# A change to a kernel

A Trainium2 kernel in Tile. Each change is traced through the code before it is run; then its result is given, and at the end why.

## The inputs

From the reference program:

~~~python
D_MODEL = 1024
BATCH = 1
SEQ = 1024
DEPTH = 1
HEAD_DIM = 64
ATTN_HEADS = 8
ATTN_WIDTH = ATTN_HEADS * HEAD_DIM
ROPE_DIM = HEAD_DIM // 4
ROPE_THETA = 500000.0
DILATED_PATTERNS = ((128, 1), (512, 4), (2048, 16))
HG_HEADS = 4
HG_EXPAND = 128
HG_VDIM = 128
HG_KDIM = HG_HEADS * HG_EXPAND
HG_WIDTH = HG_HEADS * HG_VDIM
HG_CHUNK = 64
MIX_WIDTH = ATTN_WIDTH + HG_WIDTH
IN_SIZES = (ATTN_WIDTH, ATTN_WIDTH, ATTN_WIDTH, HG_KDIM, HG_KDIM, HG_WIDTH, HG_WIDTH)
IN_COLS = sum(IN_SIZES)
D_FF = 2816
EPS = 1e-6
NEG_INF = -1e30
kernel_name = 'hymba_longnet_hgrn2_macaron_block'
_drawn_inputs = setup_inputs
def setup_inputs(seed: int = 0) -> dict:
    key = jax.random.key(seed)
    ks = jax.random.split(key, 20)
    f32 = jnp.float32
    def nrm(k, shape, fan_in):
        return jax.random.normal(k, shape, f32) * (fan_in ** -0.5)
    def gain(k, shape):
        return 1.0 + 0.02 * jax.random.normal(k, shape, f32)
    return {
        'x': jax.random.normal(ks[0], (BATCH, SEQ, D_MODEL), f32),
        'ffn1_norm': gain(ks[1], (DEPTH, D_MODEL)),
        'ffn1_w1': nrm(ks[2], (DEPTH, D_MODEL, D_FF), D_MODEL),
        'ffn1_w3': nrm(ks[3], (DEPTH, D_MODEL, D_FF), D_MODEL),
        'ffn1_w2': nrm(ks[4], (DEPTH, D_FF, D_MODEL), D_FF),
        'mix_norm': gain(ks[5], (DEPTH, D_MODEL)),
        'w_in': nrm(ks[6], (DEPTH, D_MODEL, IN_COLS), D_MODEL),
        'q_norm': gain(ks[7], (DEPTH, HEAD_DIM)),
        'k_norm': gain(ks[8], (DEPTH, HEAD_DIM)),
        'hg_lb_logits': 0.1 * jax.random.normal(ks[9], (DEPTH + 1, HG_KDIM), f32),
        'hg_out_norm': gain(ks[10], (DEPTH, HG_VDIM)),
        'w_out': nrm(ks[11], (DEPTH, MIX_WIDTH, D_MODEL), MIX_WIDTH),
        'ffn2_norm': gain(ks[12], (DEPTH, D_MODEL)),
        'ffn2_w1': nrm(ks[13], (DEPTH, D_MODEL, D_FF), D_MODEL),
        'ffn2_w3': nrm(ks[14], (DEPTH, D_MODEL, D_FF), D_MODEL),
        'ffn2_w2': nrm(ks[15], (DEPTH, D_FF, D_MODEL), D_FF),
    }
def setup_inputs(seed=0):
    import zlib
    import numpy as np
    out = dict(_drawn_inputs(seed))
    spreads = {}
    factors = {'ffn1_norm': 5.018,
     'mix_norm': 3.17,
     'q_norm': 8.0,
     'k_norm': 8.0,
     'hg_out_norm': 6.46,
     'ffn2_norm': 7.812}
    for name, (base, spread) in spreads.items():
        noise = np.random.default_rng([zlib.crc32(name.encode()), seed]).standard_normal(out[name].shape)
        drawn = base * np.exp(spread * noise) if base else spread * noise
        out[name] = __import__('jax').numpy.asarray(drawn.astype(out[name].dtype))
    for name, factor in factors.items():
        out[name] = (out[name] * factor).astype(out[name].dtype)
    return out
~~~

## The kernel

This version passes the check below. Lines that stand in the diff are not repeated here, as marked.

~~~python
from contextlib import ExitStack
import numpy as np
import concourse.bass as bass
import concourse.tile as tile
from concourse import mybir
from concourse.masks import make_identity
from concourse._compat import with_exitstack
F32 = mybir.dt.float32
F32R = mybir.dt.float32r
I32 = mybir.dt.int32
BF16 = mybir.dt.bfloat16
AF = mybir.ActivationFunctionType
ALU = mybir.AluOpType
AX = mybir.AxisListType
PSUM = bass.MemoryType.PSUM
DRAM = bass.MemoryType.DRAM
P = 128
S = 1024
D = 1024
FF = 2816
NT = S // P
KT = D // P
FT = FF // P
HD = 64
# ... lines 25 to 30 stand in the diff
EPS = 1e-6
BIG = 1e30
PATTERNS = ((128, 1), (512, 4), (2048, 16))
@with_exitstack
def hymba_kernel(ctx: ExitStack, tc: tile.TileContext, a, out, stop=None):
    nc = tc.nc
    mm = nc.tensor.matmul
    cst = ctx.enter_context(tc.tile_pool(name="cst", bufs=1))
    ident = cst.tile([P, P], F32, name="ident")
    make_identity(nc, ident)
    nhalf = cst.tile([P, 8], F32, name="nhalf")
    nc.vector.memset(nhalf, -0.5)
    eps_t = cst.tile([P, 1], F32, name="eps_t")
    nc.vector.memset(eps_t, EPS)
    dram = ctx.enter_context(tc.tile_pool(name="dram", bufs=1, space=DRAM))
    xs = [[dram.tile([P, D], F32, name=f"xs{i}_{t}") for t in range(NT)] for i in range(2)]
    gd = [[[dram.tile([P, 512], F32, name=f"gd{i}_{f}_{j}") for j in range(2)] for f in range(FT)] for i in range(2)]
    def pool(name, bufs=1, st=ctx, **kw):
        return st.enter_context(tc.tile_pool(name=name, bufs=bufs, reuse_waits="tile", **kw))
    def split(rhi, rlo, src, eng=None):
        nc.scalar.copy(rhi, src)
# ... lines 52 to 58 stand in the diff
        ms = wk.tile([P, 1], F32, tag="ms", name=f"ms{t}", bufs=2)
# ... lines 60 to 66 stand in the diff
        res = []
        for g in range(2):
            pt = ps.tile([P, 4, P], F32, tag=tag, name=f"pt{t}_{g}", bufs=bufs)
            for k in range(4):
                nc.tensor.transpose(pt[:, k, :], xn[:, (4 * g + k) * P:(4 * g + k + 1) * P], ident)
            res.append(pt)
        return res
    def load_gain(name, wk):
        g = wk.tile([P, D], F32, tag="gain", name=f"gain_{name}")
        nc.scalar.dma_start(g, a[name])
        return g
    def token_side(t, xn, cb, wk, ps, tag, bufs):
        s = t % 4
        def unit(c, j):
            return cb[:, s, 2 * c + j, :]
        def val(c, j):
            return unit(c, j).bitcast(F32)
        def tmp(n):
            return wk.tile([P, 512], F32, tag="tmp", name=f"{n}_{t}", bufs=4)
        p1, p2 = [flat(p) for p in transposed(t, xn, ps, tag, bufs)]
        if t < 4:
            split(unit(0, 0), unit(0, 1), p1)
            split(unit(1, 0), unit(1, 1), p2)
            return
        t1, t2, t3, t4 = (tmp(f"t{i}") for i in range(4))
        nc.vector.tensor_sub(t1, p1, val(0, 0))
        nc.gpsimd.tensor_sub(t1, t1, val(0, 1))
        x12 = t3
        nc.scalar.copy(x12, p1)
        nc.vector.tensor_sub(t3, p2, x12)
        split(unit(2, 0), unit(2, 1), p2)
        nc.vector.tensor_sub(t2, p2, t1)
        split(unit(5, 0), unit(5, 1), t3, nc.gpsimd)
        split(unit(3, 0), unit(3, 1), t1, nc.gpsimd)
        split(unit(4, 0), unit(4, 1), t2)
# ... lines 102 to 116 stand in the diff
            for k in range(4):
                ks = slice(k * P, k * P + P)
# ... lines 119 to 125 stand in the diff
                nc.scalar.activation(res, ap, AF.Silu)
                gates[fp, r, c] = res
# ... lines 128 to 138 stand in the diff
            first[fp, wi] = bank, c1
            return a12, bank
        def early2(fp, wi, a12, bank):
            product(bank, parts(a12), 1, False)
            out(fp, wi, 0, 0, flat(bank), half(f"u{fp}", "u", 2) if wi == 0 else None)
        def late(fp, wi, a12=None):
            load(fp, wi, 1)
            bank, c1 = first.pop((fp, wi))
            (a11, _12), (a21, a22) = raws.pop((fp, wi, 0)), raws.pop((fp, wi, 1))
            s1, s2, s3, s4 = (wc.tile([P, 512], F32, tag="s", name=f"s{j}", bufs=4) for j in range(4))
            nc.gpsimd.tensor_add(s1, a21, a22)
# ... lines 150 to 157 stand in the diff
            if a12 is not None:
                early2(fp, wi, *a12)
            product(bb, parts(s3), 5, False)
            nc.vector.tensor_add(u3, flat(bb), c1)
            product(bc, parts(s1), 3, True)
            nc.vector.tensor_add(u3, flat(bc), u3)
            out(fp, wi, 1, 1, u3, u3)
            product(bb, parts(a22), 6, False)
            nc.vector.tensor_add(c1, flat(bb), c1)
            out(fp, wi, 1, 0, c1, c1)
# ... lines 168 to 226 stand in the diff
        g2 = load_gain("mix_norm", wk)
        def done1(t, py):
            x_t = wk.tile([P, D], F32, tag="xo", name=f"xo{t}", bufs=4)
            nc.scalar.dma_start(x_t, a["x"][t])
            for hf in range(2):
# ... lines 232 to 247 stand in the diff
    nc.vector.tensor_scalar(gn[:, 0:2, :], gn[:, 0:2, :], -(HD ** -0.5), None, op0=ALU.mult)
    rope = mp.tile([P, NT, 2, 16], F32, name="rope")
    nc.scalar.dma_start(rope, a["rope"])
    maskn = mp.tile([P, S], F32, name="maskn")
    nc.scalar.dma_start(maskn, a["maskn"])
    tril = mp.tile([P, P], I32, name="tril")
    nc.scalar.dma_start(tril, a["tril"])
    ones = mp.tile([P, P], F32, name="ones")
    nc.vector.memset(ones, 1.0)
    won = mp.tile([P, 1], F32, name="won")
    nc.scalar.dma_start(won, a["hg_out_norm"])
    lg = mp.tile([P, 2, HG], F32, name="lg")
    nc.scalar.dma_start(lg, a["hg_lb"])
    lb = mp.tile([P, 2, HG], F32, name="lb")
    lm = mp.tile([P, HG], F32, name="lm")
    nc.vector.tensor_tensor(lm, lg[:, 0, :], lg[:, 1, :], op=ALU.max)
    for i in range(2):
        nc.vector.tensor_sub(lg[:, i, :], lg[:, i, :], lm)
    nc.scalar.activation(lg, lg, AF.Exp)
    nc.vector.tensor_add(lm, lg[:, 0, :], lg[:, 1, :])
# ... lines 268 to 276 stand in the diff
            nc.gpsimd.memset(b, 0.0)
        fst = hp.tile([P, S], F32, name="fst", bufs=1)
        nc.gpsimd.memset(fst, 0.0)
        zero = hp.tile([P, P], F32, name="zero", bufs=1)
        nc.gpsimd.memset(zero, 0.0)
        def project(j):
            u = [ps.tile([P, 512], F32, tag="pj", name=f"pj{j}_{h}", bufs=3) for h in range(2)]
            w = []
            for c in range(2):
                raw = ww.tile([P, 4, P], F32, tag="raw", name=f"hraw{j}_{c}", bufs=3)
                nc.sync.dma_start(raw, a["w_hg"][j, :, 4 * c:4 * c + 4, :])
                w.append(ww.tile([P, 2, 4, P], F32R, tag="w", name=f"hw{j}_{c}", bufs=4))
                split(w[c][:, 0], w[c][:, 1], raw)
            for h in range(2):
                for k in range(KT):
                    for wj, r in ((0, hH), (0, hL), (1, hH)):
# ... lines 293 to 330 stand in the diff
            kt = hp.tile([P, NT, P], F32, tag="kt", name=f"kt{h}")
            for src, dst in ((vt, v), (ke, kt)):
                for g in range(2):
                    pt = ps.tile([P, 4, P], F32, tag="m", name=f"hpt{h}_{g}", bufs=3)
                    for k in range(4):
                        c = 4 * g + k
                        nc.tensor.transpose(pt[:, k, :], src[:, c * P:(c + 1) * P], ident)
                    nc.scalar.copy(dst[:, 4 * g:4 * g + 4, :], pt)
            ug = project(4 * h + 3)
            for c in range(2):
                nc.scalar.activation(mixR[:, h, c * 512:c * 512 + 512], ug[c], AF.Silu)
            state = zero
            for half in range(2):
                R = ps.tile([P, 4, P], F32, tag="R", name=f"R{h}_{half}")
                for q in range(4):
                    t = 4 * half + q
                    tsl = slice(t * P, (t + 1) * P)
                    am = attm[nat % 3]
                    nat += 1
                    pa = ps.tile([P, P], F32, tag="m", name=f"pa{h}_{t}", bufs=3)
                    mm(pa, kd[:, tsl], qd[:, tsl], start=True, stop=True)
                    nc.vector.copy_predicated(am, tril, pa)
                    mm(R[:, q, :], v[:, t, :], am, start=True, stop=False, skip_group_check=True)
                    for c in range(2):
                        n = 2 * t + c
                        csl = slice(n * CH, n * CH + CH)
                        rows = slice(c * CH, c * CH + CH)
                        mm(R[:, q, c * CH:c * CH + CH], state, qd[:, csl], start=False, stop=(c == 1),
                           skip_group_check=True)
                        if n < NCH - 1:
                            pu = ps.tile([P, P], F32, tag="m", name=f"pu{h}_{n}", bufs=3)
                            mm(pu, kt[rows, t, :], v[rows, t, :], start=True, stop=True)
                            ns = hp.tile([P, P], F32, tag="st", name=f"st{h}_{n}", bufs=3)
                            nc.vector.scalar_tensor_tensor(ns, state, fl[:, n:n + 1], pu, op0=ALU.mult, op1=ALU.add)
                            state = ns
                sq = hp.tile([P, 512], F32, tag="sq", name=f"sq{h}_{half}", bufs=1)
                nc.scalar.activation(sq, R, AF.Square)
                pss = ps.tile([P, 512], F32, tag="m", name=f"pss{h}_{half}", bufs=3)
                mm(pss, ones, sq, start=True, stop=True)
                rs = hp.tile([P, 512], F32, tag="rs", name=f"rs{h}_{half}", bufs=1)
                nc.scalar.activation(rs, pss, AF.Sqrt, scale=1.0 / P, bias=eps_t)
                nc.vector.reciprocal(rs, rs)
                nc.vector.tensor_mul(rs, R.rearrange("p a b -> p (a b)"), rs)
# ... lines 374 to 380 stand in the diff
            for k in range(0, KT, 2):
                raw = ww.tile([P, 2, 384], F32, tag="raw", name=f"araw{pr}_{k}", bufs=3)
                nc.sync.dma_start(raw, a["w_at"][pr, :, k:k + 2, :])
                w = ww.tile([P, 2, 2, 384], F32R, tag="w", name=f"aw{pr}_{k}", bufs=4)
                split(w[:, 0], w[:, 1], raw)
                wt[pr, k], wt[pr, k + 1] = w[:, :, 0, :], w[:, :, 1, :]
        def stage_a(pr, t):
            tsl = slice(t * P, (t + 1) * P)
            pj = ps.tile([P, 384], F32, tag="pj", name=f"apj{pr}_{t}", bufs=2)
            n = 0
            for k in range(KT):
                w = wt[pr, k]
                for l, j in ((hH, 0), (hH, 1), (hL, 0)):
                    mm(pj, l[:, k, tsl], w[:, j, :], start=(n == 0), stop=(n == 3 * KT - 1))
                    n += 1
                if k < KT - 1:
                    yield
            if t % 4 == 0:
                kk = ap.tile([P, 2, 2, 512], F32R, tag="kk", name=f"kk{pr}_{t}", bufs=3)
                V = ap.tile([P, 4, 2, HD + 1], F32, tag="V", name=f"V{pr}_{t}", bufs=3)
                nc.gpsimd.memset(V[:, :, :, HD:HD + 1], 1.0)
                kv[pr, t // 4] = kk, V
            V = kv[pr, t // 4][1]
            sq = ap.tile([P, 256], F32, tag="sq", name=f"asq{pr}_{t}")
            nc.scalar.activation(sq, pj[:, 0:256], AF.Square)
            qk = ap.tile([P, 4, HD], F32, tag="qk", name=f"qk{pr}_{t}")
            nc.vector.tensor_tensor(qk, pj[:, 0:256].rearrange("p (g d) -> p g d", g=4), gn, op=ALU.mult)
            nc.scalar.copy(V[:, t % 4, :, 0:HD], pj[:, 256:384].rearrange("p (h d) -> p h d", h=2))
            ss = ap.tile([P, 4], F32, tag="ss", name=f"ass{pr}_{t}")
            nc.vector.tensor_reduce(out=ss, in_=sq.rearrange("p (g d) -> p g d", g=4), op=ALU.add, axis=AX.X)
            nc.vector.tensor_scalar(ss, ss, 1.0 / HD, EPS, op0=ALU.mult, op1=ALU.add)
            ra = ap.tile([P, 4, 16], F32, tag="ra", name=f"ra{pr}_{t}")
            rb = ap.tile([P, 4, 16], F32, tag="rb", name=f"rb{pr}_{t}")
            nc.gpsimd.tensor_mul(ra, qk[:, :, 0:16], rope[:, t, 0, :].unsqueeze(1).broadcast_to([P, 4, 16]))
            nc.gpsimd.tensor_mul(rb[:, :, 0:8], qk[:, :, 8:16],
                                 rope[:, t, 1, 0:8].unsqueeze(1).broadcast_to([P, 4, 8]))
            nc.gpsimd.tensor_mul(rb[:, :, 8:16], qk[:, :, 0:8],
                                 rope[:, t, 1, 8:16].unsqueeze(1).broadcast_to([P, 4, 8]))
            nc.gpsimd.tensor_add(qk[:, :, 0:16], ra, rb)
            rst = ap.tile([P, 4], F32, tag="rst", name=f"arst{pr}_{t}")
            nc.gpsimd.tensor_tensor(out=rst, in0=ss, in1=nhalf[:, 0:4], op=ALU.pow)
            qk2 = ap.tile([P, 4, 2, HD], F32, tag="qk2", name=f"qk2{pr}_{t}")
            nc.vector.tensor_tensor(qk2, qk.unsqueeze(2).broadcast_to([P, 4, 2, HD]),
                                    rst.unsqueeze(2).unsqueeze(3).broadcast_to([P, 4, 2, HD]), op=ALU.mult)
            qs[pr, t] = qk2
        def stage_b(pr, t):
            kk = kv[pr, t // 4][0]
            csl = slice((t % 4) * P, (t % 4 + 1) * P)
            qk2 = qs.pop((pr, t))
            pt = ps.tile([P, 4, P], F32, tag="tr", name=f"apt{pr}_{t}")
            for g in range(4):
                nc.tensor.transpose(pt[:, g, :], qk2[:, g, :, :].rearrange("p a d -> p (a d)"), ident)
            qHL = ap.tile([P, 2, P], F32R, tag="qHL", name=f"qHL{pr}_{t}", bufs=3)
            nc.scalar.copy(qHL, pt[:, 0:2, :])
            nc.vector.tensor_sub(qHL[HD:P], pt[HD:P, 0:2, :], qHL[HD:P].bitcast(F32))
            split(kk[:, 0, :, csl], kk[:, 1, :, csl], pt[:, 2:4, :])
            qs[pr, t] = qHL
            yield
        def stage_s(pr, t):
            qHL = qs.pop((pr, t))
            nk = (t + 1) * P
            for h in range(2):
                pr_ = ap.tile([P, S], F32, tag="p", name=f"p{pr}_{t}_{h}", bufs=4)
                nm = ap.tile([P, 2], F32, tag="nm", name=f"nm{pr}_{t}_{h}", bufs=3)
                for c in range(0, nk, 512):
                    w = min(nk - c, 512)
                    sp = ps.tile([P, 512], F32, tag="s", name=f"sp{pr}_{t}_{h}_{c}", bufs=3)
                    kc = kv[pr, c // 512][0]
                    for j in range(2):
                        mm(sp[:, :w], qHL[:, h, :], kc[:, j, h, :w], start=(j == 0), stop=(j == 1))
                    nc.vector.tensor_tensor_reduce(out=pr_[:, c:c + w], in0=sp[:, :w],
                                                   in1=maskn[:, S - nk + c:S - nk + c + w], scale=1.0, scalar=3e38,
                                                   op0=ALU.add, op1=ALU.min, accum_out=nm[:, c // 512:c // 512 + 1])
                if nk > 512:
                    nc.vector.tensor_tensor(nm[:, 0:1], nm[:, 0:1], nm[:, 1:2], op=ALU.min)
                nc.scalar.activation(pr_[:, :nk], pr_[:, :nk], AF.Exp, bias=nm[:, 0:1], scale=-1.0)
                prob[pr, t, h] = pr_
                yield
        def stage_c(pr, t):
            pTs = []
            for h in range(2):
                pr_ = prob.pop((pr, t, h))
                pT = ap.tile([P, NT, P], F32, tag="pT", name=f"pT{pr}_{t}_{h}")
                for j0 in range(0, t + 1, 4):
                    j1 = min(t + 1, j0 + 4)
                    pp = ps.tile([P, 4, P], F32, tag="tr", name=f"pp{pr}_{t}_{h}_{j0}")
                    for j in range(j0, j1):
                        nc.tensor.transpose(pp[:, j - j0, :], pr_[:, j * P:(j + 1) * P], ident)
                    if j0 == 0:
                        nc.vector.tensor_copy(pT[:, j0:j1, :], pp[:, :j1 - j0, :])
                    else:
                        nc.scalar.copy(pT[:, j0:j1, :], pp[:, :j1 - j0, :])
                pTs.append(pT)
                yield
            po = ps.tile([P, 2, HD + 1], F32, tag="o", name=f"po{pr}_{t}", bufs=1)
            for h in range(2):
                for j in range(t + 1):
                    mm(po[:, h, :], pTs[h][:, j, :], kv[pr, j // 4][1][:, j % 4, h, :], start=(j == 0), stop=(j == t))
                if h == 0:
                    yield
            rc = ap.tile([P, 2], F32, tag="rc", name=f"rc{pr}_{t}")
            nc.vector.reciprocal(rc, po[:, :, HD])
            ao = ap.tile([P, 2, HD], F32, tag="ao", name=f"ao{pr}_{t}")
            nc.vector.tensor_tensor(ao, po[:, :, 0:HD], rc.unsqueeze(2).broadcast_to([P, 2, HD]), op=ALU.mult)
            yield
            pt = ps.tile([P, 4, P], F32, tag="tr", name=f"aot{pr}_{t}")
            nc.tensor.transpose(pt[:, 0, :], ao.rearrange("p h d -> p (h d)"), ident)
            nc.scalar.copy(mixA[:, pr, t * P:(t + 1) * P], pt[:, 0, :])
        def go(g, n=1):
            for _ in range(n):
                if g is not None:
                    next(g, None)
        steps = [(pr, t) for pr in range(NPAIR) for t in range(NT)]
        weights(0)
        gc = None
        with tc.manual_schedule(engines=ORDERED):
            for i in range(len(steps) + 4):
                old = gc
                ga = stage_a(*steps[i]) if i < len(steps) else None
                gs = stage_s(*steps[i - 2]) if 2 <= i < len(steps) + 2 else None
                gc = stage_c(*steps[i - 3]) if 3 <= i < len(steps) + 3 else None
                gb = stage_b(*steps[i - 1]) if 1 <= i < len(steps) + 1 else None
                d = dict(a=ga, o=old, s=gs, c=gc, b=gb)
                for g in SEQ:
                    go(d[g])
# ... lines 506 to 541 stand in the diff
                    c = xo[t][:, hf * 512:hf * 512 + 512]
# ... lines 543 to 559 stand in the diff
            for hf in range(2):
# ... lines 561 to 567 stand in the diff
        r = [w[0].reshape(KT, P, FT, P).transpose(2, 1, 0, 3) for w in (w1, w3)]
        return c(np.stack(r, axis=1))
    def row(v):
        return c(np.broadcast_to(v.reshape(1, -1), (P, v.size)))
    win = i["w_in"][0].reshape(KT, P, 7, 4, P)
    heads = np.stack([win[:, :, s] for s in (4, 3, 5, 6)], axis=3)
    pairs = np.stack([win[:, :, s] for s in (0, 1, 2)], axis=3)
    d = {
        "x": c(i["x"].reshape(NT, P, D)),
        "ffn1_w13": w13(i["ffn1_w1"], i["ffn1_w3"]),
        "ffn2_w13": w13(i["ffn2_w1"], i["ffn2_w3"]),
        "ffn1_w2": c(i["ffn1_w2"].reshape(FT, P, D)),
        "ffn2_w2": c(i["ffn2_w2"].reshape(FT, P, D)),
        "w_hg": c(heads.transpose(2, 3, 1, 0, 4).reshape(16, P, KT, P)),
        "w_at": c(pairs.transpose(2, 1, 0, 3, 4).reshape(NPAIR, P, KT, 384)),
        "w_out": c(i["w_out"].reshape(KT, P, D)),
        "ffn1_norm": row(i["ffn1_norm"]),
        "mix_norm": row(i["mix_norm"]),
        "ffn2_norm": row(i["ffn2_norm"]),
        "q_norm": c(np.broadcast_to(i["q_norm"].reshape(1, 1, HD), (P, 2, HD))),
        "k_norm": c(np.broadcast_to(i["k_norm"].reshape(1, 1, HD), (P, 2, HD))),
        "hg_lb": c(i["hg_lb_logits"].reshape(2, HG, P).transpose(2, 0, 1)),
        "hg_out_norm": c(i["hg_out_norm"].reshape(P, 1)),
    }
    inv = (500000.0 ** (-np.arange(0, 16, 2) / 16)).astype(np.float32)
    ang = (np.arange(S, dtype=np.float32)[:, None] * inv[None, :]).astype(np.float64)
    co, si = np.cos(ang), np.sin(ang)
    tab = np.stack([np.concatenate([co, co], 1), np.concatenate([-si, si], 1)], 1).astype(np.float32)
    d["rope"] = c(tab.reshape(NT, P, 2, 16).transpose(1, 0, 2, 3))
    dist = (S - P) + np.arange(P)[:, None] - np.arange(S)[None, :]
    times = sum(((dist >= 0) & (dist <= w) & (dist % dl == 0)).astype(np.int64) for w, dl in PATTERNS)
    d["maskn"] = np.where(times > 0, -np.log(np.maximum(times, 1)), BIG).astype(np.float32)
    s_, t_ = np.arange(P)[:, None], np.arange(P)[None, :]
    d["tril"] = ((s_ <= t_) & (s_ // CH == t_ // CH)).astype(np.int32)
    return d
def kernel(**inputs):
    import concourse.bacc as bacc
    from concourse.bass_utils import run_bass_kernel_spmd
    arrays = _lay_out({k: np.asarray(v) for k, v in inputs.items()})
    nc = bacc.Bacc("TRN2", target_bir_lowering=False, num_devices=1)
    aps = {
        n: nc.dram_tensor(f"in_{n}", v.shape, mybir.dt.from_np(v.dtype), kind="ExternalInput").ap()
        for n, v in arrays.items()
    }
    out = nc.dram_tensor("out_x", (NT, P, D), F32, kind="ExternalOutput").ap()
    with tile.TileContext(nc) as tc:
        hymba_kernel(tc, aps, out)
    r = run_bass_kernel_spmd(nc, [{f"in_{n}": v for n, v in arrays.items()}], core_ids=[0])
    return r.results[0]["out_x"].reshape(1, S, D)
~~~

## The check

Each version is built for the chip and then run in the instruction-level simulator with its race detector on. The run must end, and the outputs must be finite and agree with the reference within bounds. A version can fail by a data race, a semaphore race, a deadlock, NaN or inf, wrong values, a read of memory that it has not written, or a refusal by the build. The simulator fills memory that was never written with NaN and refuses most reads of bytes that still belong to an earlier tile. Tile gives a tile its slot at its first write; tiles of one tag take their slots in the order in which the code first writes them, while other ready work may be reordered; a deadlock over slots is found when the kernel is built. The race detector takes semaphore waits and drains, with what follows from them, as order. Queue order serves between TensorE's matmuls and transposes, except in the row-tile case below; on another engine it does not order a compute instruction's write after an earlier compute instruction's read, whatever the distance. It also counts as data races, when nothing orders them, two engines on one PSUM bank and 32-partition quadrant, reads included; two matmuls from different row tiles of one tiling mode into one bank and quadrant; and two Pool instructions in which different Q7 cores both read or both write the same 16 partitions, the cores being counted from each operand's start partition. A wait on an engine's compute instruction covers its earlier compute instructions. Most reads of SBUF or PSUM bytes last written under another tensor's name are refused, padding included.

## Change 1, to the kernel above

~~~diff
--- before.py
+++ after.py
@@ -25,6 +25,8 @@
 NPAIR = 4
 HG = 4
 SEQ = "aosacaasacabcaca"
+AHEAD1 = {4: (0, 0), 5: (0, 1), 6: (1, 0)}
+AHEAD2 = {6: (0, 0), 7: (0, 1)}
 ORDERED = {mybir.EngineType.PE}
 CH = 64
 NCH = S // CH
@@ -52,7 +54,7 @@
         (eng or nc.vector).tensor_sub(rlo, src, rhi.bitcast(F32))
     def flat(x):
         return x.rearrange("p a b -> p (a b)")
-    def normed(t, x_t, gain_bc, wk):
+    def normed(t, x_t, gain_bc, wk, bufs=2):
         junk = wk.tile([P, D], BF16, tag="junk", name=f"junk{t}")
         ss = wk.tile([P, 1], F32, tag="ss", name=f"ss{t}", bufs=2)
         nc.scalar.activation(junk, x_t, AF.Square, accum_out=ss)
@@ -60,7 +62,7 @@
         nc.vector.tensor_scalar(ms, ss, 1.0 / D, EPS, op0=ALU.mult, op1=ALU.add)
         rstd = wk.tile([P, 1], F32, tag="rstd", name=f"rstd{t}", bufs=2)
         nc.gpsimd.tensor_tensor(out=rstd, in0=ms, in1=nhalf[:, 0:1], op=ALU.pow)
-        xn = wk.tile([P, D], F32, tag="x", name=f"xn{t}", bufs=2)
+        xn = wk.tile([P, D], F32, tag="x", name=f"xn{t}", bufs=bufs)
         nc.vector.scalar_tensor_tensor(xn, x_t, rstd, gain_bc, op0=ALU.mult, op1=ALU.mult)
         return xn
     def transposed(t, xn, ps, tag, bufs):
@@ -102,15 +104,15 @@
         nc.gpsimd.tensor_sub(t4, val(1, 0), t2)
         nc.gpsimd.tensor_add(t4, t4, val(1, 1))
         split(unit(6, 0), unit(6, 1), t4)
-    def hidden(i, cb, wa, wb, wc, ps, ahead):
+    def hidden(i, cb, wa, wb, wc, ps):
         w13 = a[f"ffn{i + 1}_w13"]
         raws, first, gates = {}, {}, {}
         def load(fp, wi, c):
-            r = wa.tile([P, KT, P], F32, tag="raw", name=f"raw{fp}_{wi}_{c}", bufs=4)
+            r = wa.tile([P, KT, P], F32, tag="raw", name=f"raw{fp}_{wi}_{c}", bufs=3)
             nc.sync.dma_start(r, w13[2 * fp + c, wi])
             raws[fp, wi, c] = flat(r[:, 0:4, :]), flat(r[:, 4:8, :])
         def parts(src):
-            w = wa.tile([P, 2, 512], F32R, tag="w", name="wparts", bufs=6)
+            w = wa.tile([P, 2, 512], F32R, tag="w", name="wparts", bufs=4)
             split(w[:, 0, :], w[:, 1, :], src)
             return w
         def product(bank, w, c, start):
@@ -119,7 +121,7 @@
                 for wj, bj in ((0, 0), (0, 1), (1, 0)):
                     mm(bank, w[:, wj, ks], cb[:, :, 2 * c + bj, ks], start=(start and k == 0 and (wj, bj) == (0, 0)),
                        stop=(k == 3 and wj == 1), skip_group_check=True)
-        def half(n, tag="c", bufs=10):
+        def half(n, tag="c", bufs=8):
             return wb.tile([P, 512], F32, tag=tag, name=n, bufs=bufs)
         def out(fp, wi, r, c, ap, res):
             if wi == 0:
@@ -128,11 +130,11 @@
                 return
             g = gates.pop((fp, r, c))
             (nc.vector if (r, c) in ((0, 0), (1, 1)) else nc.gpsimd).tensor_mul(g, g, ap)
-            nc.sync.dma_start(gd[i][2 * fp + r][c], g)
+            nc.scalar.dma_start(gd[i][2 * fp + r][c], g)
         def early(fp, wi):
             load(fp, wi, 0)
             a11, a12 = raws[fp, wi, 0]
-            bank = ps.tile([P, 4, P], F32, tag="b", name=f"ba{fp}_{wi}", bufs=8)
+            bank = ps.tile([P, 4, P], F32, tag="y", name=f"ba{fp}_{wi}", bufs=6)
             product(bank, parts(a11), 0, True)
             c1 = half(f"c1{fp}_{wi}")
             nc.scalar.copy(c1, flat(bank))
@@ -150,8 +152,8 @@
             nc.gpsimd.tensor_sub(s2, s1, a11)
             nc.gpsimd.tensor_sub(s3, a11, a21)
             nc.gpsimd.tensor_sub(s4, _12, s2)
-            bb = ps.tile([P, 4, P], F32, tag="b", name=f"bb{fp}_{wi}", bufs=8)
-            bc = ps.tile([P, 4, P], F32, tag="b", name=f"bc{fp}_{wi}", bufs=8)
+            bb = ps.tile([P, 4, P], F32, tag="y", name=f"bb{fp}_{wi}", bufs=6)
+            bc = ps.tile([P, 4, P], F32, tag="y", name=f"bc{fp}_{wi}", bufs=6)
             u2, u3 = half(f"u2{fp}_{wi}"), half(f"u3{fp}_{wi}")
             product(bb, parts(s2), 4, True)
             nc.vector.tensor_add(u2, flat(bb), c1)
@@ -168,59 +170,74 @@
             product(bc, parts(s4), 2, False)
             nc.vector.tensor_add(u2, flat(bc), u2)
             out(fp, wi, 0, 1, u2, u2)
-        for n, (fp, wi) in enumerate(ahead):
+        done = []
+        def ahead(fp, wi):
             early2(fp, wi, *early(fp, wi))
-        yield
-        for fp in range(FT // 2):
-            for wi in range(2):
-                if (fp, wi) in ahead:
-                    late(fp, wi)
-                else:
-                    late(fp, wi, early(fp, wi))
-    def back(i, yp, ps, finish):
+            done.append((fp, wi))
+        def rest():
+            for fp in range(FT // 2):
+                for wi in range(2):
+                    if (fp, wi) in done:
+                        late(fp, wi)
+                    else:
+                        late(fp, wi, early(fp, wi))
+        return ahead, rest
+    def back(i, ya, yb, ps, finish):
+        later = []
         for hh in range(2):
             py = [[ps.tile([P, 512], F32, tag="y", name=f"py{hh}_{q}_{hf}", bufs=8) for hf in range(2)] for q in range(4)]
             for f in range(FT):
-                raw = yp.tile([P, 512], F32, tag="graw", name=f"graw{f}", bufs=4)
+                yp, n = (ya, 1) if (hh, f) == (0, 0) else (yb, 3)
+                raw = yp.tile([P, 512], F32, tag="graw", name=f"graw{f}", bufs=n)
                 nc.sync.dma_start(raw, gd[i][f][hh])
-                raw2 = yp.tile([P, D], F32, tag="raw", name=f"raw2{f}", bufs=3)
+                raw2 = yp.tile([P, D], F32, tag="raw", name=f"raw2{f}", bufs=n)
                 nc.sync.dma_start(raw2, a[f"ffn{i + 1}_w2"][f])
-                g = yp.tile([P, 2, 512], F32R, tag="g", name=f"g{f}", bufs=3)
+                g = yp.tile([P, 2, 512], F32R, tag="g", name=f"g{f}", bufs=n)
                 split(g[:, 0, :], g[:, 1, :], raw)
-                w = yp.tile([P, 2, D], F32R, tag="w2", name=f"w2{f}", bufs=3)
+                w = yp.tile([P, 2, D], F32R, tag="w2", name=f"w2{f}", bufs=n)
                 split(w[:, 0, :], w[:, 1, :], raw2)
                 for q in range(4):
                     for n, (gj, wj) in enumerate(((0, 0), (0, 1), (1, 0))):
                         for hf in range(2):
                             mm(py[q][hf], g[:, gj, q * P:q * P + P], w[:, wj, hf * 512:hf * 512 + 512],
                                start=(f == 0 and n == 0), stop=(f == FT - 1 and n == 2))
+            for r in later:
+                r()
             for q in range(4):
-                finish(4 * hh + q, py[q])
-    right = ctx.enter_context(ExitStack())
+                r = finish(4 * hh + q, py[q])
+                if r is not None:
+                    if hh == 0:
+                        later.append(r)
+                    else:
+                        r()
+    big = ctx.enter_context(ExitStack())
     st = ctx.enter_context(ExitStack())
-    cbp = pool("cb1", st=right, side="right")
+    cbp = pool("cb1", st=big)
     cb = cbp.tile([P, 4, 14, 512], F32R, name="cb1")
     wa = pool("f1a", st=st)
     wb = pool("f1b", st=st)
+    wc = pool("f1c", st=st)
     ps = pool("ps1", st=st, space=PSUM)
+    ahead, rest = hidden(0, cb, wa, wb, wc, ps)
     with ExitStack() as s2:
-        wk = pool("n1", st=s2)
+        wk = pool("n1", st=s2, side="right")
         g1 = load_gain("ffn1_norm", wk)
-        def start(t):
-            x_t = wk.tile([P, D], F32, tag="xi", name=f"x{t}", bufs=2)
-            nc.sync.dma_start(x_t, a["x"][t])
-            token_side(t, normed(t, x_t, g1, wk), cb, wk, ps, "b", 8)
-        for t in range(NT):
-            start(t)
-    wc = pool("f1c", st=st)
-    for _ in hidden(0, cb, wa, wb, wc, ps, [(0, 0), (0, 1)]):
-        pass
+        with tc.manual_schedule(engines=ORDERED):
+            for t in range(NT):
+                x_t = wk.tile([P, D], F32, tag="xi", name=f"x{t}", bufs=2)
+                nc.sync.dma_start(x_t, a["x"][t])
+                token_side(t, normed(t, x_t, g1, wk), cb, wk, ps, "tr", 2)
+                if t in AHEAD1:
+                    ahead(*AHEAD1[t])
+    s2 = ctx.enter_context(ExitStack())
+    ya = pool("y1a", st=s2, side="right")
+    rest()
     st.close()
-    right.close()
-    hp_ = pool("hplain", st=right, side="right")
+    big.close()
+    hp_ = pool("hplain", st=big)
     hH = hp_.tile([P, KT, S], F32R, name="hH")
     hL = hp_.tile([P, KT, S], F32R, name="hL")
-    with ExitStack() as s2:
+    with s2:
         yp = pool("y1", st=s2)
         wk = pool("n1b", st=s2)
         ps = pool("ps1b", st=s2, space=PSUM)
@@ -232,16 +249,19 @@
                 c = x_t[:, hf * 512:hf * 512 + 512]
                 nc.vector.scalar_tensor_tensor(c, py[hf], 0.5, c, op0=ALU.mult, op1=ALU.add)
             nc.scalar.dma_start(xs[0][t], x_t)
-            for g, pt in enumerate(transposed(t, normed(t, x_t, g2, wk), ps, "y", 8)):
-                ks, tsl = slice(4 * g, 4 * g + 4), slice(t * P, (t + 1) * P)
-                split(hH[:, ks, tsl], hL[:, ks, tsl], pt)
-        back(0, yp, ps, done1)
+            xn = normed(t, x_t, g2, wk, 5)
+            def rest():
+                for g, pt in enumerate(transposed(t, xn, ps, "y", 8)):
+                    ks, tsl = slice(4 * g, 4 * g + 4), slice(t * P, (t + 1) * P)
+                    split(hH[:, ks, tsl], hL[:, ks, tsl], pt)
+            return rest
+        back(0, ya, yp, ps, done1)
     mx = ctx.enter_context(ExitStack())
-    mp = mx.enter_context(tc.tile_pool(name="mix", bufs=1, reuse_waits="tile"))
+    mp = mx.enter_context(tc.tile_pool(name="mix", bufs=1, side="right", reuse_waits="tile"))
     mixR = mp.tile([P, HG, S], F32, name="mixR")
     mixA = mp.tile([P, NPAIR, S], F32, name="mixA")
     mc = mx.enter_context(ExitStack())
-    mp = mc.enter_context(tc.tile_pool(name="mixc", bufs=1, reuse_waits="tile"))
+    mp = mc.enter_context(tc.tile_pool(name="mixc", bufs=1, side="right", reuse_waits="tile"))
     gn = mp.tile([P, 4, HD], F32, name="gn")
     nc.scalar.dma_start(gn[:, 0:2, :], a["q_norm"])
     nc.scalar.dma_start(gn[:, 2:4, :], a["k_norm"])
@@ -268,9 +288,9 @@
     nc.vector.reciprocal(lm, lm)
     nc.vector.tensor_mul(lb[:, 0, :], lg[:, 0, :], lm)
     nc.vector.tensor_scalar(lb[:, 1, :], lb[:, 0, :], -1.0, 1.0, op0=ALU.mult, op1=ALU.add)
-    ww = mc.enter_context(tc.tile_pool(name="ww", bufs=1, reuse_waits="tile"))
+    ww = mc.enter_context(tc.tile_pool(name="ww", bufs=1, side="right", reuse_waits="tile"))
     with ExitStack() as st:
-        hp = st.enter_context(tc.tile_pool(name="hg", bufs=2, reuse_waits="tile"))
+        hp = st.enter_context(tc.tile_pool(name="hg", bufs=2, side="right", reuse_waits="tile"))
         ps = st.enter_context(tc.tile_pool(name="psh", bufs=2, space=PSUM, reuse_waits="tile"))
         attm = [hp.tile([P, P], F32, name=f"attm{i}", bufs=1) for i in range(3)]
         for b in attm:
@@ -293,38 +313,38 @@
                         mm(u[h], w[k // 4][:, wj, k % 4, :], r[:, k, h * 512:h * 512 + 512],
                            start=(k == 0 and (wj, r) == (0, hH)), stop=(k == KT - 1 and wj == 1))
             return u
-        def big(n, bufs=2):
+        def wide(n, bufs=2):
             return hp.tile([P, S], F32, tag=n, name=n, bufs=bufs)
         nat = 0
         for h in range(HG):
             uf, uq, ui, ug = (slice(0, 0),) * 4
             uf = project(4 * h)
-            f = big("f", 1)
+            f = wide("f", 1)
             for c in range(2):
                 nc.scalar.activation(f[:, c * 512:c * 512 + 512], uf[c], AF.Sigmoid)
             nc.vector.tensor_scalar(f, f, lb[:, 1, h:h + 1], lb[:, 0, h:h + 1], op0=ALU.mult, op1=ALU.add)
-            kd = big("kd")
+            kd = wide("kd")
             nc.vector.tensor_scalar(kd, f, -1.0, 1.0, op0=ALU.mult, op1=ALU.add)
             f3, s3 = f.rearrange("p (n c) -> p n c", c=CH), fst.rearrange("p (n c) -> p n c", c=CH)
             nc.vector.tensor_copy(s3[:, :, 0:1], f3[:, :, 0:1])
             nc.vector.memset(f3[:, :, 0:1], 0.0)
-            FP = big("FP", 1)
+            FP = wide("FP", 1)
             nc.vector.tensor_tensor_scan(FP, f, fst, 0.0, op0=ALU.mult, op1=ALU.add)
-            rec = big("rec", 1)
+            rec = wide("rec", 1)
             nc.vector.reciprocal(rec, FP)
             fl = hp.tile([P, NCH], F32, tag="fl", name=f"fl{h}")
             nc.vector.tensor_copy(fl, FP.rearrange("p (n c) -> p n c", c=CH)[:, :, CH - 1])
             nc.gpsimd.tensor_mul(kd, kd, rec)
-            ke = big("ke", 1)
+            ke = wide("ke", 1)
             nc.vector.tensor_tensor(ke.rearrange("p (n c) -> p n c", c=CH), kd.rearrange("p (n c) -> p n c", c=CH),
                                     fl.unsqueeze(2).broadcast_to([P, NCH, CH]), op=ALU.mult)
             uq = project(4 * h + 1)
-            qd = big("qd")
+            qd = wide("qd")
             for c in range(2):
                 cs = slice(c * 512, c * 512 + 512)
                 nc.vector.tensor_mul(qd[:, cs], uq[c], FP[:, cs])
             ui = project(4 * h + 2)
-            vt = big("vt", 1)
+            vt = wide("vt", 1)
             for c in range(2):
                 nc.scalar.copy(vt[:, c * 512:c * 512 + 512], ui[c])
             v = hp.tile([P, NT, P], F32, tag="v", name=f"v{h}")
@@ -374,7 +394,7 @@
                 m = mixR[:, h, half * 512:half * 512 + 512]
                 nc.vector.scalar_tensor_tensor(m, rs, won, m, op0=ALU.mult, op1=ALU.mult)
     with ExitStack() as st:
-        ap = st.enter_context(tc.tile_pool(name="at", bufs=2, reuse_waits="tile"))
+        ap = st.enter_context(tc.tile_pool(name="at", bufs=2, side="right", reuse_waits="tile"))
         ps = st.enter_context(tc.tile_pool(name="psa", bufs=2, space=PSUM, reuse_waits="tile"))
         wt, kv, qs, prob = {}, {}, {}, {}
         def weights(pr):
@@ -506,36 +526,49 @@
                 if i < len(steps) and steps[i][1] == NT - 1 and steps[i][0] + 1 < NPAIR:
                     weights(steps[i][0] + 1)
     mc.close()
-    right.close()
-    cbp = pool("cb2", st=right, side="right")
+    big.close()
+    cbp = pool("cb2", st=big)
     cb = cbp.tile([P, 4, 14, 512], F32R, name="cb2")
+    s4 = ctx.enter_context(ExitStack())
     with ExitStack() as st:
-        wk = pool("n2", st=st)
-        op = pool("op", st=st)
-        ps = pool("pso", st=st, space=PSUM)
+        groups = ((0, 1, 2), (3, 4, 5), (6, 7))
+        def mixed(t, m, j):
+            return cb[:, t % 4, 4 * (1 + t // 4) + 2 * (m // 4) + j, (m % 4) * P:(m % 4) * P + P]
+        now = tc.cur_priority
+        for n, g in enumerate(groups):
+            tc.cur_priority = now + 400 * n
+            for src, u in ((mixR, 2), (mixA, 0)):
+                for t in g:
+                    v = [cb[:, t % 4, 4 * (1 + t // 4) + u + j, :].rearrange("p (m c) -> p m c", m=4) for j in range(2)]
+                    split(v[0], v[1], src[:, :, t * P:(t + 1) * P])
+        tc.cur_priority = now
+        mx.close()
+        wb = pool("f2b", st=s4, side="right")
+        wc = pool("f2c", st=s4, side="right")
+        wa = pool("f2a", st=s4, side="right")
+        s5 = ctx.enter_context(ExitStack())
+        ps = pool("pso", st=s5, space=PSUM)
+        ahead, rest = hidden(1, cb, wa, wb, wc, ps)
+        wk = pool("n2", st=st, side="right")
         order = [4, 5, 6, 7, 0, 1, 2, 3]
         g3 = load_gain("ffn2_norm", wk)
-        def mixed(t, m, j):
-            return cb[:, t % 4, 4 * (1 + t // 4) + 2 * (m // 4) + j, (m % 4) * P:(m % 4) * P + P]
-        for src, u in ((mixR, 2), (mixA, 0)):
-            for t in range(NT):
-                v = [cb[:, t % 4, 4 * (1 + t // 4) + u + j, :].rearrange("p (m c) -> p m c", m=4) for j in range(2)]
-                split(v[0], v[1], src[:, :, t * P:(t + 1) * P])
-        for g in ((0, 1, 2), (3, 4, 5), (6, 7)):
+        for n, g in enumerate(groups):
             py = {(t, hf): ps.tile([P, 512], F32, tag="y", name=f"po{t}_{hf}", bufs=6) for t in g for hf in range(2)}
             xo = {}
             for t in g:
                 xo[t] = wk.tile([P, D], F32, tag="xo", name=f"xo2{t}", bufs=3)
                 nc.sync.dma_start(xo[t], xs[0][t])
             for m in order:
-                raw = op.tile([P, D], F32, tag="raw", name=f"oraw{m}", bufs=3)
+                raw = wa.tile([P, D], F32, tag="raw", name=f"oraw{m}", bufs=3)
                 nc.sync.dma_start(raw, a["w_out"][m])
-                wo = op.tile([P, 2, D], F32R, tag="wo", name=f"wo{m}", bufs=2)
-                split(wo[:, 0, :], wo[:, 1, :], raw)
+                wo = []
+                for hf in range(2):
+                    wo.append(wa.tile([P, 2, 512], F32R, tag="w", name=f"wo{m}_{hf}", bufs=4))
+                    split(wo[hf][:, 0, :], wo[hf][:, 1, :], raw[:, hf * 512:hf * 512 + 512])
                 for t in g:
                     for l, j in ((0, 0), (0, 1), (1, 0)):
                         for hf in range(2):
-                            mm(py[t, hf], mixed(t, m, l), wo[:, j, hf * 512:hf * 512 + 512],
+                            mm(py[t, hf], mixed(t, m, l), wo[hf][:, j, :],
                                start=(m == order[0] and (l, j) == (0, 0)), stop=(m == order[-1] and l == 1))
             for t in g:
                 for hf in range(2):
@@ -543,17 +576,15 @@
                     nc.vector.tensor_add(c, py[t, hf], c)
                 nc.scalar.dma_start(xs[1][t], xo[t])
                 token_side(t, normed(t, xo[t], g3, wk), cb, wk, ps, "tr", 2)
-    mx.close()
-    with ExitStack() as st:
-        wa = pool("f2a", st=st)
-        wc = pool("f2c", st=st)
-        wb = pool("f2b", st=st)
-        ps = pool("ps2", st=st, space=PSUM)
-        for _ in hidden(1, cb, wa, wb, wc, ps, [(0, 0), (0, 1)]):
-            pass
-    with ExitStack() as st:
-        yp = pool("y2", st=st)
-        ps = pool("ps2b", st=st, space=PSUM)
+                if t in AHEAD2:
+                    ahead(*AHEAD2[t])
+    with ExitStack() as s2:
+        ya = pool("y2a", st=s2, side="right")
+        rest()
+        s5.close()
+        big.close()
+        yp = pool("y2", st=s2)
+        ps = pool("ps2b", st=s2, space=PSUM)
         def done2(t, py):
             x_t = yp.tile([P, D], F32, tag="xo", name=f"xo{t}", bufs=4)
             nc.scalar.dma_start(x_t, xs[1][t])
@@ -561,7 +592,7 @@
                 c = x_t[:, hf * 512:hf * 512 + 512]
                 nc.vector.scalar_tensor_tensor(c, py[hf], 0.5, c, op0=ALU.mult, op1=ALU.add)
                 nc.sync.dma_start(out[t, :, hf * 512:hf * 512 + 512], c)
-        back(1, yp, ps, done2)
+        back(1, ya, yp, ps, done2)
 def _lay_out(i):
     c = np.ascontiguousarray
     def w13(w1, w3):
~~~

### Trace

1. The hunks in order.
 - Constants: `AHEAD1` has three entries, `AHEAD2` two.
 - `normed`: the "x" tile takes a `bufs` argument.
 - `hidden`: tag "raw" goes from 4 to 3 slots, "w" 6 to 4, "c" 10 to 8; PSUM tag "b" of 8 becomes "y" of 6; the `gd` store moves to the ACT queue; the generator becomes two functions, `ahead` and `rest`.
 - `back`: the first f of hh 0 takes its tiles from `ya` with 1 slot, the others from `yb` with 3; the tail of `finish` is deferred.
 - FFN1 front: pools move between sides, tokens run under a manual PE order, and `ahead` runs after t = 4, 5 and 6.
 - `done1`: returns a closure; "x" has 5 slots.
 - Mixer pools go to the right side; `big` is renamed `wide`.
 - Output projection: priorities are set, `wo` is split into two "w" tiles, `oraw` shares tag "raw" with `hidden`, and `ahead` runs after t = 6 and 7.
 - FFN2: the pool order changes.

2. Does `ahead` read units of `cb` that are not yet written? `early` calls `product(bank, parts(a11), 0, True)` and `early2` calls `product(bank, parts(a12), 1, False)`. These read `cb[:, :, 2 * c + bj, ks]` for c = 0 and 1, over all four s. For t < 4 the code writes `split(unit(0, 0), unit(0, 1), p1)` and `split(unit(1, 0), unit(1, 1), p2)`. After t = 3 all sixteen pieces exist, and the first `ahead` stands after t = 4. This closes.

3. PSUM in "ps1": "tr" 2 plus "y" 6 gives 8 banks, one 2 KiB tile each. Each `ahead` takes one `ba`, read last in `early2`'s `out(fp, wi, 0, 0, flat(bank), ...)`. `late` pops `bank` but its products go to `bb` and `bc`, so a `ba` is free once its `ahead` ends. Three aheads hold no bank lastingly.

4. Slots of "raw" in f1a, now `bufs=3`. `load` creates one tile per (fp, wi, c) and keeps views in `raws`. The run by hand:
 - t = 4: `ahead(0, 0)` does `load(0, 0, 0)`, so `raw0_0_0` takes slot 0.
 - t = 5: `ahead(0, 1)` puts `raw0_1_0` in slot 1.
 - t = 6: `ahead(1, 0)` puts `raw1_0_0` in slot 2.
 - t = 7: no entry in `AHEAD1`.
 - `rest()` begins with fp = 0, wi = 0; (0, 0) is in `done`, so `late(0, 0)` runs. Its first line is `load(fp, wi, 1)`, which needs a fourth slot for `raw0_0_1`.

 Is one of the three tiles finished by then? That depends on the remaining readers.

5. Readers of `raw0_0_0` after `ahead`: `late` pops `(a11, _12), (a21, a22) = raws.pop((fp, wi, 0)), raws.pop((fp, wi, 1))`. It then runs `nc.gpsimd.tensor_add(s1, a21, a22)`, `nc.gpsimd.tensor_sub(s2, s1, a11)`, `nc.gpsimd.tensor_sub(s3, a11, a21)` and `nc.gpsimd.tensor_sub(s4, _12, s2)`. `a11` and `_12` are views of `raw0_0_0`; `a21` and `a22` are views of `raw0_0_1`.
 So `raw0_0_0` is released only after s2, s3 and s4. Each of these needs data of `raw0_0_1`, directly or through s1 and s2. `raw0_0_1` gets a slot only when one of the three is released.

6. Can `raw0_1_0` or `raw1_0_0` go first? They are read by `late(0, 1)` and `late(1, 0)` in the same way. Those need `raw0_1_1` and `raw1_0_1`, which are also "raw" tiles, first written after `raw0_0_1` in code order. Tiles of one tag are first written in code order, so neither can overtake. Even without that rule, each would need a fourth slot. The cycle is closed: the write of `raw0_0_1` waits for the release of `raw0_0_0`, which waits for s2, which waits for `raw0_0_1`.
 The counts before the change fit: two aheads in 4 slots left two free, so `load(0, 0, 1)` had slot 2. The later pairs need two tiles at a time.

7. Could another pool serve? `load` always uses `wa`, which is `pool("f1a", st=st)` with the explicit `bufs=3`. The hidden line between `load` and the use is covered by the diff: `early` keeps no copy in another tile, and c1 holds only the product. The finding stands.

8. FFN2 for comparison: `AHEAD2` holds two raws, (0, 0, 0) and (0, 1, 0), in the same 3 slots. `load(0, 0, 1)` takes the third; after s4 and `parts(a22)` both (0, 0) tiles go free and `late(0, 1)` proceeds. But after `ahead(0, 0)` at t = 6, no `oraw` follows, since (6, 7) is the last group. This one closes.

9. Other slots in phase 1. "c" of 8: three c1 tiles are held, and `late` adds u2 and u3, which fits at the start. "u" of 2: u0 is consumed by `ahead(0, 1)` through `gates.pop`, u1 comes at (1, 0). "w" of 4: each parts tile ends with its product. Nothing further here blocks before step 5.

10. Space, in case the build refuses first. FFN1: cb 4*14*512*4 = 114688; f1a 3*4096 + 4*4096 = 28672; f1b 8*2048 + 2*2048 = 20480; f1c 8192; n1 4096 + 8192 + 8192 + 2048 + 8192 = 30720. The sum is 202752 plus under 1 KiB of small tiles, below about 208 KiB. FFN2's front: 114688 + 57344 + n2 34816 = 206848, plus under 1 KiB, leaves more than 5 KiB. Phase y1: 65536 + 55296 + 43008 + 18432 = 182272. None refuses.

11. `back`: `(hh, f) == (0, 0)` takes the `ya` tiles once each, so one slot suffices. The inner `for n, ...` rebinds n only after its use. The deferred closures capture their own `xn`: hh 0 makes four, with "x" 5 slots; they run after hh 1's products are issued, but `transposed` needs "y" banks of 8. With hh 1's eight `py` in use, the closures run before `finish` of hh 1 reads them. The hh 1 `py` for q = 0 is released only by that `finish`. Is this a second cycle? Engines other than the queue order do not force it: `pt` waits for hh 1's q 0 banks to be read by `done1`, whose `scalar_tensor_tensor` depends only on `py` and `x_t`. "xo" has 4 slots, and hh 0's `xn` already read its `x_t` in `normed`, so x_t frees. It closes if that later DVE work may be reordered ahead of the split; the manual order on PE is not active there.

12. Weighing: step 5 is a slot cycle that holds on every schedule, with four live "raw" tiles needed and three slots given. It is met when the kernel is built, while slots are assigned, before any instruction runs. Step 11's doubt is weaker and comes later. The forecast is a deadlock over the "raw" slots at `late(0, 0)` in FFN1.

Verdict before the run: it deadlocks (chance of passing: 4 in 100).

### Result

The version deadlocked.

~~~text
DeadlockException: Deadlock detected!
Tile raw0_0_1_580 (needed by I-581, InstDMACopy from kernel.py::112) is waiting for a slot of tag 'raw' of pool 'f1a' (bufs=3); all of that tag's slots are held by raw0_0_0_338, raw0_1_0_417, raw1_0_0_496.
If the tiles on a line above must be live at the same time, raise bufs= for their tag or give some of them another tag.
  line 644, in kernel: with tile.TileContext(nc) as tc:
~~~

## Trying a fix

Steps 4 to 6 found this fault: raw0_0_1, wanted by the DMA in `load`, is the fourth live "raw" tile of f1a, whose bufs=3 slots hold raw0_0_0, raw0_1_0 and raw1_0_0. FFN1 needs four slots; FFN2 and its `oraw` keep three.

~~~diff
--- before.py
+++ after.py
@@ -109,5 +109,5 @@
         raws, first, gates = {}, {}, {}
         def load(fp, wi, c):
-            r = wa.tile([P, KT, P], F32, tag="raw", name=f"raw{fp}_{wi}_{c}", bufs=3)
+            r = wa.tile([P, KT, P], F32, tag="raw", name=f"raw{fp}_{wi}_{c}", bufs=4 - i)
             nc.sync.dma_start(r, w13[2 * fp + c, wi])
             raws[fp, wi, c] = flat(r[:, 0:4, :]), flat(r[:, 4:8, :])
~~~

With i = 0 there are four slots, so raw0_0_1 can be written and `late(0, 0)` then frees two; each later pair fits. FFN1's front grows by 4096 to 206848 bytes plus under 1 KiB, below about 208 KiB. FFN2 keeps bufs=3, matching `oraw`. What remains is a hidden second fault, such as the deferred closures on tag "y" or an untested race; the slot counts of "c" and "y" seem to close. Chance of passing: 77 in 100.

The patched version passed the check.

The run confirms that four "raw" slots let FFN1 build with all three entries of `AHEAD1`, and that no second fault, the deferred closures on tag "y" included, stops the check. The patched version was not run on a chip. The patch cures the fault for the check. It gives up only FFN1's cut from 4 slots to 3, which is 4096 bytes per partition; all three entries of `AHEAD1` stay. No other printed place needs mending.

## Why change 1 failed

A tag needs a slot for each tile that early calls leave live, plus one for the partner that their last readers need, where that partner takes a slot of the same tag. The rule comes from the code and the message. Before the change, `bufs=4` against the two pairs in FFN1's `ahead` list protected these lines, because the partner always found a free slot.

On a chip. The build stops while the instructions are being ordered, so no program exists and nothing reaches a chip.

The trace in hindsight. Steps 4 to 6 decided it, and the message confirms the tile, pool and holders. Step 11 states the code order rightly: the closures in `later` stand before the `finish` of hh 1 that reads the eight `py`. It closed its worry on the reordering of ready DVE work. The failing build stopped earlier and left that open; the patched version leaves those lines alone and passes, so they do not deadlock. Step 3's bank count and the sums of step 10 stand: 202752 and 206848 recount. The patched version raises the first by 4096 and leaves the second as it is.

To carry over. When a change runs more work ahead or cuts a tag's slots, count the tiles left live by the early calls plus the partner that their last readers need; where that partner takes a slot of the same tag, slots must exceed the early tiles.
